# Start-up of the fused block: PSUM bank use and ordering of the warm-up, conditioning-column and lead projection matmuls

A Trainium2 kernel in Tile, reviewed for correctness before it was run.

## The reference

~~~python
import jax, jax.numpy as jnp
from jax import lax
import numpy as np
D_MODEL = 2048
BATCH = 1
SEQ = 256
DEPTH = 1
CHUNK = 64
CONV_W = 3
D_CONV = D_MODEL
N_HEADS = 16
N_KV_HEADS = 4
HEAD_DIM = 128
GROUP = N_HEADS // N_KV_HEADS
D_ATTN = N_HEADS * HEAD_DIM
D_KV = N_KV_HEADS * HEAD_DIM
IDX_HEADS = 16
IDX_DIM = 64
IDX_W_SCALE = (IDX_HEADS * IDX_DIM) ** -0.5
TOPK_MAX = 256
Q_BLOCK = 128
D_FF = 5632
ALPHA = (2.0 * DEPTH) ** 0.25
BETA = (8.0 * DEPTH) ** -0.25
LN_EPS = 1e-5
N_MOD = 6
_IN_SIZES = (D_CONV, D_CONV, D_CONV,
             D_ATTN, D_KV, D_KV,
             IDX_HEADS * IDX_DIM, IDX_DIM, IDX_HEADS,
             D_MODEL, D_MODEL)
D_IN = sum(_IN_SIZES)
kernel_name = "hybrid_shortconv_dsa_convffn_deepnorm_adaln"
def layer_norm(x, g, b):
    xf = x.astype(jnp.float32)
    mu = jnp.mean(xf, axis=-1, keepdims=True)
    var = jnp.mean(jnp.square(xf - mu), axis=-1, keepdims=True)
    y = (xf - mu) * lax.rsqrt(var + LN_EPS)
    return (y * g.astype(jnp.float32) + b.astype(jnp.float32)).astype(x.dtype)
def causal_dwconv(h, w):
    S = h.shape[1]
    hp = jnp.pad(h, ((0, 0), (CONV_W - 1, 0), (0, 0)))
    out = hp[:, 0:S] * w[0]
    for j in range(1, CONV_W):
        out = out + hp[:, j:j + S] * w[j]
    return out
def dsa_attention(q, k, v, q_idx, k_idx, w_idx):
    B, S = q.shape[0], q.shape[1]
    topk = min(TOPK_MAX, S // 4)
    nblk = S // Q_BLOCK
    key_pos = jnp.arange(S)
    f32 = jnp.float32
    k_idx32 = k_idx.astype(f32)
    def to_blocks(a):
        return jnp.swapaxes(a.reshape((B, nblk, Q_BLOCK) + a.shape[2:]), 0, 1)
    def block_fn(args):
        blk, qb, qib, wb = args
        q_pos = blk * Q_BLOCK + jnp.arange(Q_BLOCK)
        limit = (q_pos // CHUNK + 1) * CHUNK
        admissible = key_pos[None, :] < limit[:, None]
        dots = jnp.einsum('bqhd,bsd->bqhs', qib.astype(f32), k_idx32)
        score = jnp.einsum('bqh,bqhs->bqs', wb.astype(f32), jax.nn.relu(dots))
        score = jnp.where(admissible[None], score, -jnp.inf)
        _, sel = lax.top_k(score, topk)
        valid = sel < limit[None, :, None]
        ks = jax.vmap(lambda kb, ib: kb[ib])(k, sel)
        vs = jax.vmap(lambda vb, ib: vb[ib])(v, sel)
        qg = qb.reshape(B, Q_BLOCK, N_KV_HEADS, GROUP, HEAD_DIM)
        logits = jnp.einsum('bqngd,bqknd->bqngk', qg.astype(f32), ks.astype(f32)) * (HEAD_DIM ** -0.5)
        logits = jnp.where(valid[:, :, None, None, :], logits, -jnp.inf)
        p = jax.nn.softmax(logits, axis=-1)
        o = jnp.einsum('bqngk,bqknd->bqngd', p, vs.astype(f32))
        return o.reshape(B, Q_BLOCK, D_ATTN).astype(q.dtype)
    out = lax.map(block_fn, (jnp.arange(nblk), to_blocks(q), to_blocks(q_idx), to_blocks(w_idx)))
    return jnp.swapaxes(out, 0, 1).reshape(B, S, D_ATTN)
def setup_inputs(seed: int = 0) -> dict:
    key = jax.random.key(seed)
    ks = jax.random.split(key, 20)
    f32 = jnp.float32
    L = DEPTH
    def nrm(k, shape, scale):
        return jax.random.normal(k, shape, f32) * scale
    return {
        "x": nrm(ks[0], (BATCH, SEQ, D_MODEL), 1.0),
        "c": nrm(ks[1], (BATCH, D_MODEL), 1.0),
        "w_cond": nrm(ks[2], (L, D_MODEL, N_MOD * D_MODEL), 0.2 * D_MODEL ** -0.5),
        "b_cond": nrm(ks[3], (L, N_MOD * D_MODEL), 0.01),
        "w_in": nrm(ks[4], (L, D_MODEL, D_IN), D_MODEL ** -0.5),
        "conv_a": nrm(ks[5], (L, CONV_W, D_CONV), CONV_W ** -0.5),
        "idx_kn_g": 1.0 + nrm(ks[6], (L, IDX_DIM), 0.02),
        "idx_kn_b": nrm(ks[7], (L, IDX_DIM), 0.02),
        "w_a": nrm(ks[8], (L, D_CONV, D_MODEL), D_CONV ** -0.5),
        "w_b": nrm(ks[9], (L, D_ATTN, D_MODEL), D_ATTN ** -0.5),
        "w_o": nrm(ks[10], (L, D_MODEL, D_MODEL), BETA * D_MODEL ** -0.5),
        "ln1_g": 1.0 + nrm(ks[11], (L, D_MODEL), 0.02),
        "ln1_b": nrm(ks[12], (L, D_MODEL), 0.02),
        "w_up": nrm(ks[13], (L, D_MODEL, 2 * D_FF), D_MODEL ** -0.5),
        "conv_f": nrm(ks[14], (L, CONV_W, D_FF), CONV_W ** -0.5),
        "w_down": nrm(ks[15], (L, D_FF, D_MODEL), BETA * D_FF ** -0.5),
        "ln2_g": 1.0 + nrm(ks[16], (L, D_MODEL), 0.02),
        "ln2_b": nrm(ks[17], (L, D_MODEL), 0.02),
    }
def reference(x, c, w_cond, b_cond, w_in, conv_a, idx_kn_g, idx_kn_b, w_a, w_b, w_o,
              ln1_g, ln1_b, w_up, conv_f, w_down, ln2_g, ln2_b):
    B, S, D = x.shape
    offsets = [int(o) for o in np.cumsum(_IN_SIZES)[:-1]]
    c_act = jax.nn.silu(c)
    for l in range(DEPTH):
        mod = (jnp.einsum('bd,de->be', c_act, w_cond[l]) + b_cond[l])[:, None, :]
        sh_m, sc_m, g_m, sh_f, sc_f, g_f = jnp.split(mod, N_MOD, axis=-1)
        u = x * (1.0 + sc_m) + sh_m
        proj = jnp.einsum('bsd,de->bse', u, w_in[l])
        cb, cc, ch, q, k, v, qi, ki, wi, ga, gb = jnp.split(proj, offsets, axis=-1)
        y_a = cb * causal_dwconv(cc * ch, conv_a[l])
        ki = layer_norm(ki, idx_kn_g[l], idx_kn_b[l])
        y_b = dsa_attention(q.reshape(B, S, N_HEADS, HEAD_DIM),
                            k.reshape(B, S, N_KV_HEADS, HEAD_DIM),
                            v.reshape(B, S, N_KV_HEADS, HEAD_DIM),
                            qi.reshape(B, S, IDX_HEADS, IDX_DIM),
                            ki,
                            wi * IDX_W_SCALE)
        merged = (jax.nn.sigmoid(ga) * jnp.einsum('bsc,cd->bsd', y_a, w_a[l])
                  + jax.nn.sigmoid(gb) * jnp.einsum('bsc,cd->bsd', y_b, w_b[l]))
        mix_out = jnp.einsum('bsd,de->bse', merged, w_o[l])
        x = layer_norm(ALPHA * x + (1.0 + g_m) * mix_out, ln1_g[l], ln1_b[l])
        u = x * (1.0 + sc_f) + sh_f
        h_act, h_gate = jnp.split(jnp.einsum('bsd,df->bsf', u, w_up[l]), 2, axis=-1)
        h_act = causal_dwconv(h_act, conv_f[l])
        y = jnp.einsum('bsf,fd->bsd', jax.nn.gelu(h_act) * h_gate, w_down[l])
        x = layer_norm(ALPHA * x + (1.0 + g_f) * y, ln2_g[l], ln2_b[l])
    return x
_first_inputs = setup_inputs
def setup_inputs(seed=0):
    import zlib
    import numpy as np
    out = dict(_first_inputs(seed))
    spreads = {}
    factors = {'b_cond': 4.503,
     'idx_kn_g': 8.0,
     'idx_kn_b': 8.0,
     'ln1_g': 2.769,
     'ln1_b': 2.753,
     'ln2_g': 2.91,
     'ln2_b': 2.827}
    for name, (base, spread) in spreads.items():
        noise = np.random.default_rng([zlib.crc32(name.encode()), seed]).standard_normal(out[name].shape)
        drawn = base * np.exp(spread * noise) if base else spread * noise
        out[name] = __import__('jax').numpy.asarray(drawn.astype(out[name].dtype))
    for name, factor in factors.items():
        out[name] = (out[name] * factor).astype(out[name].dtype)
    return out
_narrow_inputs = setup_inputs
def setup_inputs(seed=0):
    out = dict(_narrow_inputs(seed))
    wider = {'idx_kn_g': 7.9, 'idx_kn_b': 9.12, 'ln2_g': 3.26, 'ln2_b': 3.27}
    for name, times in wider.items():
        mean = out[name].mean()
        out[name] = (mean + times * (out[name] - mean)).astype(out[name].dtype)
    return out
_drawn_inputs = setup_inputs
def setup_inputs(seed=0):
    import zlib
    import numpy as np
    out = dict(_drawn_inputs(seed))
    spreads = {}
    factors = {}
    for name, (base, spread) in spreads.items():
        noise = np.random.default_rng([zlib.crc32(name.encode()), seed]).standard_normal(out[name].shape)
        drawn = base * np.exp(spread * noise) if base else spread * noise
        out[name] = __import__('jax').numpy.asarray(drawn.astype(out[name].dtype))
    for name, factor in factors.items():
        out[name] = (out[name] * factor).astype(out[name].dtype)
    return out
~~~

## The kernel before

This version deadlocked:

~~~text
DeadlockException: Deadlock detected!
Tile lead_240 (needed by I-247, InstMatmult from kernel.py::249) is waiting for a slot of tag 'mm' of pool 'psum' (bufs=5); all of that tag's slots are held by cond_133, lead_225, lead_226, lead_239, warm_132.
Tile raw_418 (needed by I-419, InstDMACopy from kernel.py::87) is waiting for a slot of tag 'raw' (without tag= or offset=, a tile's tag is its name) of pool 'wts' (bufs=4); all of that tag's slots are held by raw_283, raw_394, raw_402, raw_405.
If the tiles on a line above must be live at the same time, raise bufs= for their tag or give some of them another tag.
  line 1105, in kernel: nc = build({n: v.shape for n, v in arrays.items()})
  line 1099, in build: with tile.TileContext(nc, schedule_with_timeline_sim=True) as tc:
~~~

Parts that the change does not touch are left out, as marked.

~~~python
from contextlib import ExitStack
import numpy as np
import concourse.bass as bass
import concourse.tile as tile
from concourse import mybir
from concourse._compat import with_exitstack
from concourse.masks import make_identity
F32 = mybir.dt.float32
F32R = mybir.dt.float32r
AF = mybir.ActivationFunctionType
ALU = mybir.AluOpType
AX = mybir.AxisListType
P = 128
D = 2048
S = 256
KB = D // P
NT = S // P
G4 = 4
DFF = 5632
NFF = DFF // P
FF1 = 24
HEADS, KVH, HD = 16, 4, 128
IH, IDIM = 16, 64
TOPK = 64
CHUNK = 64
EPS = 1e-5
ALPHA = 2.0 ** 0.25
LOGIT_SCALE = HD ** -0.5
IDX_SCALE = (IH * IDIM) ** -0.5
NEG = -3.0e38
TAKEN = -3.3e38
OFF = -1.0e37
NSEG = 16
SEGS = ((0, 2, 4, 10, 512), (0, 4, 10, 16, 512), (2, 4, 0, 10, 512), (4, 8, 0, 10, 512),
        (4, 8, 10, 16, 512), (8, 12, 10, 16, 512), (8, 16, 0, 8, 256), (8, 12, 8, 10, 512),
        (12, 16, 8, 16, 512))
AHEAD = 3
LOADS = 4
SMALL_BLOCKS = 6
WARM = (6, 8, 18, 8)
SMALL = 10
C_B, C_C, C_H, C_Q, C_K, C_V, C_QI, C_KI, C_GA, C_GB = (
    0, 2048, 4096, 6144, 8192, 8704, 9216, 10240, 10320, 12368)
class Step:
    def __init__(self, src, mm, after, width, cond, hold, by_hand):
        self.src, self.mm, self.after, self.width = src, mm, after, width
        self.cond, self.hold, self.by_hand = cond, hold, by_hand
        self.r = self.w = None
        self.small = False
class Load:
    def __init__(self, src, width, use, small=False):
        self.src, self.width, self.use, self.small = src, width, use, small
@with_exitstack
def hybrid_block(ctx: ExitStack, tc: tile.TileContext, t, out):
    nc = tc.nc
    PSUM = bass.MemoryType.PSUM
    const = ctx.enter_context(tc.tile_pool(name="const", bufs=1))
    wts = ctx.enter_context(tc.tile_pool(name="wts", bufs=1))
    acts = ctx.enter_context(tc.tile_pool(name="acts", bufs=1))
    tmp = ctx.enter_context(tc.tile_pool(name="tmp", bufs=1))
    psum = ctx.enter_context(tc.tile_pool(name="psum", bufs=1, space=PSUM))
    stream = []
    def step(src, mm=None, after=None, width=D, cond=0.0, hold=None, by_hand=False):
        s = Step(src, mm, after, width, cond, hold, by_hand)
        stream.append(s)
        return s
    def do(f, *a):
        stream.append(lambda: f(*a))
    def mark():
        m = object()
        stream.append(m)
        return m
    def row(ap, n0, n):
        return bass.AP(tensor=ap.tensor, offset=ap.offset + n0, ap=[[0, P], [1, n]])
    def act(name, dt=F32):
        return acts.tile([P, G4, S], dt, tag="act", bufs=25, name=name)
    def rows_tile(name):
        return acts.tile([P, NT, 512], F32, tag="act", bufs=25, name=name)
    def t1k(name):
        return tmp.tile([P, S], F32, tag="t1k", bufs=5, name=name)
    def bank(name):
        return psum.tile([P, 512], F32, tag="mm", bufs=5, name=name)
    def abank(name):
        return psum.tile([P, 512], F32, tag="at", bufs=3, name=name)
    def raw(src, width=D):
        r = wts.tile([P, D], F32, tag="raw", bufs=LOADS, name="raw")
        nc.sync.dma_start(r[:, :width], src)
        return r
    def upper(s, r):
        n = s.width
        hi = wts.tile([P, D], F32R, tag="hi", bufs=4, name="hi")
        nc.scalar.copy(hi[:, :n], r[:, :n])
        s.r, s.w = r, (hi,)
    def lower(s):
        n, r, (hi,) = s.width, s.r, s.w
        lo = wts.tile([P, D], F32R, tag="lo", bufs=4, name="lo")
        nc.vector.tensor_sub(lo[:, :n], r[:, :n], hi[:, :n].bitcast(F32))
        s.w = hi, lo
    def split(hi, lo, x):
        nc.scalar.copy(hi, x)
        nc.vector.tensor_sub(lo, x, hi.bitcast(F32))
    class Split:
        def __init__(self, name):
            self.name, self.tiles = name, []
        def pair(self, b):
            if b // 2 == len(self.tiles):
                self.tiles.append(acts.tile([P, 2, 2, S], F32R, tag="act", bufs=25, name=f"{self.name}{b}"))
            return self.tiles[b // 2]
        def parts(self, b):
            x = self.pair(b)
            return x[:, b % 2, 0, :], x[:, b % 2, 1, :]
        def both(self, b):
            return self.pair(b)[:, b % 2].rearrange("p a b -> p (a b)")
    def wstat(ps, w, x, m=P):
        hi, lo = w
        for k in range(KB):
            wh, wl = hi[:, k * m:(k + 1) * m], lo[:, k * m:(k + 1) * m]
            nc.tensor.matmul(ps, wh, x.both(k), start=k == 0, stop=k == KB - 1, skip_group_check=True)
            nc.tensor.matmul(ps[:, :S], wl, x.parts(k)[0], start=False, stop=k == KB - 1, skip_group_check=True)
    def total(dst, ps):
        nc.scalar.copy(dst, ps[:, S:])
        yield 2
        nc.vector.tensor_add(dst, dst, ps[:, :S])
    def xstat(ps, w, x, b0, n, first=False, last=False):
        s = slice(n * P, (n + 1) * P)
        hi, lo = w
        for i in range(G4):
            xh, xl = x.parts(b0 + i)
            o = slice(i * 512, (i + 1) * 512)
            a, z = first and i == 0, last and i == G4 - 1
            nc.tensor.matmul(ps, xh[:, s], hi[:, o], start=a, stop=False, skip_group_check=True)
            nc.tensor.matmul(ps, xh[:, s], lo[:, o], start=False, stop=False, skip_group_check=True)
            nc.tensor.matmul(ps, xl[:, s], hi[:, o], start=False, stop=z, skip_group_check=True)
    def xstat_halves(pair, w, x, b0, n, first=False, last=False):
        s = slice(n * P, (n + 1) * P)
        hi, lo = w
        for c, ps in enumerate(pair):
            for i in range(G4):
                xh, xl = x.parts(b0 + i)
                o = slice(i * 512 + c * 256, i * 512 + c * 256 + 256)
                nc.tensor.matmul(ps[:, :256], xh[:, s], hi[:, o], start=first and i == 0, stop=False,
                                 skip_group_check=True)
                nc.tensor.matmul(ps[:, :256], xh[:, s], lo[:, o], start=False, stop=False, skip_group_check=True)
                nc.tensor.matmul(ps[:, :256], xl[:, s], hi[:, o], start=False, stop=last and i == G4 - 1,
                                 skip_group_check=True)
            if last:
                yield c
    def row_of(cols, dst, g0=0):
        for g, x in enumerate(dst, g0):
            ps = abank("row")
            for i in range(4):
                k = 4 * g + i
                nc.tensor.transpose(ps[:, i * P:(i + 1) * P], cols[:, k:k + 1].to_broadcast([P, P]), ident)
            nc.scalar.copy(x, ps)
    def flat(x):
        return x.rearrange("p a b -> p (a b)")
    ends_, sides = [], []
    def spawn(work, threads=sides):
        threads.append([work, 1])
    def beside(work, *a):
        do(lambda: spawn(work(*a)))
    def hop(phase):
        for threads in (ends_, sides):
# ... lines 164 to 173 left out
    const_mhalf = const.tile([P, 1], F32)
    c_col = const.tile([P, KB], F32)
    ident = const.tile([P, P], F32)
    c_b = tmp.tile([P, D], F32, tag="row", name="c_b")
    bcond = const.tile([P, 6, KB], F32)
    mod = const.tile([P, 6, KB], F32)
    half_sums = const.tile([P, 2, 2], F32)
    lead_sums = const.tile([P, 8], F32)
    conv_a = const.tile([P, KB, 3], F32)
    conv_f = const.tile([P, NFF, 3], F32)
    ln1 = const.tile([P, 2, KB], F32)
    idx_gb = const.tile([P, 2, 2], F32)
# ... lines 186 to 196 left out
    def later_dot():
        return dot(*later.pop(0))
    u = Split("u")
    xt = {}
    def xload(g, a=0, b=G4):
        if g not in xt:
            xt[g] = act(f"xt{g}")
        nc.sync.dma_start(xt[g][:, a:b], t["x_t"][g][:, a:b])
    def modulate(k):
        g, i = divmod(k, G4)
        hi, lo = u.parts(k)
        shift, scale = mod[:, 0, k:k + 1], mod[:, 1, k:k + 1]
        x = xt[g][:, i, :]
        nc.scalar.activation(hi, x, AF.Identity, scale=scale, bias=shift)
        if k > 0:
            nc.scalar.activation(x, x, AF.Identity, scale=scale, bias=shift)
            nc.gpsimd.tensor_sub(lo, x, hi.bitcast(F32))
    def half_dot(p, k, h):
        def use(r):
            nc.vector.scalar_tensor_tensor(
                r, r, 1.0, c_b[:, h * 1024:(h + 1) * 1024], op0=ALU.mult, op1=ALU.mult,
                accum_out=half_sums[:, p, h:h + 1])
        return Load(t["w_cond"][p * KB + k][:, h * 1024:(h + 1) * 1024], 1024, use, True)
    def half_sum(k):
        nc.vector.tensor_add(half_sums[:, :, 0], half_sums[:, :, 0], bcond[:, :2, k])
        nc.vector.tensor_add(mod[:, :2, k], half_sums[:, :, 0], half_sums[:, :, 1])
    def modulated(k):
        g, i = divmod(k, G4)
        small = k < SMALL_BLOCKS
        items = [half_dot(p, k, h) for p in range(2) for h in range(2)] if small else [dot(0, k), dot(1, k)]
        if i == 2 and g < 3:
            items.insert(0, lambda: xload(g + 1))
        def make():
            yield 2
            modulate(k)
        def end():
            if small:
                half_sum(k)
            else:
                nc.vector.tensor_add(mod[:, :2, k], mod[:, :2, k], bcond[:, :2, k])
            spawn(make())
        return items + [end]
    qi, kT, q = [act(f"qi{g}") for g in range(2)], act("kT"), [act(f"q{g}") for g in range(4)]
    vt = rows_tile("v")
    cc, ch = [[rows_tile(f"{x}{g}") for g in range(4)] for x in ("cc", "ch")]
    dst = qi + [kT, vt] + q + [x for pair in zip(cc, ch) for x in pair]
    assert len(dst) == NSEG
    by_token = [3, *range(8, NSEG)]
    def seg_blocks(ps, w, k, i, n, c, first, last):
        hi, lo = w
        xh, xl = u.parts(k)
        a = slice(i * n + c * P, i * n + (c + 1) * P)
        nc.tensor.matmul(ps, hi[:, a], xh, start=first, stop=False, skip_group_check=True)
        nc.tensor.matmul(ps, hi[:, a], xl, start=False, stop=False, skip_group_check=True)
        nc.tensor.matmul(ps, lo[:, a], xh, start=False, stop=last, skip_group_check=True)
    def seg_tokens(ps, w, k0, k1, n, first=True, last=True):
        hi, lo = w
        for m in range(NT):
            s = slice(m * P, (m + 1) * P)
            for k in range(k0, k1):
                xh, xl = u.parts(k)
                a = slice((k - k0) * n, (k - k0 + 1) * n)
                nc.tensor.matmul(ps[m], xh[:, s], hi[:, a], start=first and k == k0, stop=False)
                nc.tensor.matmul(ps[m], xh[:, s], lo[:, a], start=False, stop=False)
                nc.tensor.matmul(ps[m], xl[:, s], hi[:, a], start=False, stop=last and k == k1 - 1)
    def seg_unit(sg, u, half, w, ps, first, last):
        k0, k1, _, _, n = SEGS[sg]
        if u in by_token:
            f = [ps[0], ps[1]] if n == 512 else [ps[0][:, :256], ps[0][:, 256:]]
            seg_tokens(f, w, k0, k1, n, first, last)
            return
        for c in range(n // P):
            for k in range(k0, k1):
                seg_blocks(ps[c // 2][:, c % 2 * S:(c % 2 + 1) * S], w, k, k - k0, n, c,
                           first and k == k0 and c % 2 == 0, last and k == k1 - 1)
    def seg_end(u, half, ps, keep):
        x = dst[u]
        for h, p in enumerate(ps):
            if half is not None and u in by_token:
                y, p = x[:, :, half * 256:(half + 1) * 256], p.rearrange("p (a b) -> p a b", a=2)
            else:
                b = h if half is None else half
                y = flat(x)[:, b * 512:(b + 1) * 512]
            if keep:
                nc.scalar.copy(y, p)
            else:
                nc.vector.tensor_add(y, y, p)
    made = [2]
    def blocks(to):
        items = [x for k in range(made[0], to) for x in modulated(k)]
        made[0] = max(to, made[0])
        return items
    def segments(sgs, u0, u1, to=0, late=1, each=None, then=None):
        n = SEGS[sgs[0]][4]
        units = [(u, h) for u in range(u0, u1) for h in ((None,) if n == 512 else (0, 1))]
        items, n0, at = blocks(to), 0, 0
        for i, (u, half) in enumerate(units):
            ps = []
            for sg in sgs:
                k0, k1, ua, _, _ = SEGS[sg]
                def mm(w, sg=sg, u=u, half=half, ps=ps):
                    if sg == sgs[0]:
                        ps += [bank("s") for _ in range(n // 256)]
                    seg_unit(sg, u, half, w, ps, sg == sgs[0], sg == sgs[-1])
                def after(u=u, half=half, ps=ps):
                    seg_end(u, half, ps, SEGS[sgs[0]][0] == 0)
                    if then:
                        then(u)
                    return
                    yield
                j = u - ua if half is None else 2 * (u - ua) + half
                x = step(t[f"w_s{sg}"][j], mm, after if sg == sgs[-1] else None, (k1 - k0) * n)
                x.small = sg == 0
                at += 1
                n1 = len(items) * at // (len(units) * len(sgs) - late)
                stream.extend(items[n0:n1])
                n0 = n1
            if each:
                each(i)
    lead_ps = []
    def lead_mm(k, w):
        hi, lo = w
        for j in range(4):
            if k == 0:
                lead_ps.append([(bank if 2 * j + i < 5 else abank)("lead") for i in range(2)])
            ps = lead_ps[j]
            a = slice(j * 512, (j + 1) * 512)
            if j in by_token:
                seg_tokens(ps, (hi[:, a], lo[:, a]), k, k + 1, 512, k == 0, k == 1)
                continue
            for c in range(4):
                seg_blocks(ps[c // 2][:, c % 2 * S:(c % 2 + 1) * S], w, k, j, 512, c,
                           k == 0 and c % 2 == 0, k == 1)
    def lead_split(r, w, j):
        a = slice(j * 512, (j + 1) * 512)
        nc.scalar.copy(w[0][:, a], r[:, a])
        nc.vector.tensor_sub(w[1][:, a], r[:, a], w[0][:, a].bitcast(F32))
    def first():
        make_identity(nc, ident)
        nc.sync.dma_start(c_col, t["c"])
        nc.sync.dma_start(bcond, t["b_cond"])
        nc.scalar.activation(c_col, c_col, AF.Silu)
        nc.gpsimd.tensor_scalar_add(bcond[:, 1:3], bcond[:, 1:3], 1.0)
        nc.gpsimd.tensor_scalar_add(bcond[:, 4:], bcond[:, 4:], 1.0)
        nc.vector.memset(mhalf, -0.5)
        nc.vector.memset(idx_gb, 0.0)
        ct = flat(act("cond"))
        cond = {(p, h): flat(act("cond")) for p, h in ((0, 0), (1, 0), (1, 1))}
        pieces = [(0, 0, 0, 1024), (1, 0, 0, 1024), (1, 1, 0, 512), (1, 1, 512, 1024)]
        for i, (p, h, a, b) in enumerate(pieces):
            if i == 1:
                nc.sync.dma_start(ct, t["w_c01"][0])
            nc.sync.dma_start(cond[p, h][:, a:b], t["w_cond"][p * KB][:, h * 1024 + a:h * 1024 + b])
        r = wts.tile([P, D], F32, tag="raw", bufs=LOADS, name="raw")
        nc.sync.dma_start(r[:, :512], t["w_l"][0][:, :512])
        xload(0, 0, 1)
        for j in range(1, 4):
            nc.sync.dma_start(r[:, j * 512:(j + 1) * 512], t["w_l"][0][:, j * 512:(j + 1) * 512])
        xload(0, 1, G4)
        warm, cs = bank("warm"), bank("cond")
        def keep_warm(n, x):
            for _ in range(n):
                nc.tensor.transpose(warm[:, :P], x, ident)
        keep_warm(WARM[0], ident)
        for g in range(4):
            ps = (bank if g == 3 else abank)("row")
            for i in range(4):
                nc.tensor.transpose(ps[:, i * P:(i + 1) * P],
                                    c_col[:, 4 * g + i:4 * g + i + 1].to_broadcast([P, P]), ident)
            (nc.vector.tensor_copy if g % 2 else nc.scalar.copy)(c_b[:, g * 512:(g + 1) * 512], ps)
        keep_warm(WARM[1], ident)
        for k in range(8):
            nc.tensor.matmul(cs[:, :1], ct[:, k * P:(k + 1) * P], c_col[:, 8 + k:9 + k], start=k == 0, stop=k == 7)
        keep_warm(1, cond[1, 1][:, -P:])
        keep_warm(WARM[2], ident)
        shift = lead_sums[:, 5:6]
        nc.scalar.copy(shift, cs[:, :1])
        for i, (p, h, a, b) in enumerate(pieces):
            x = cond[p, h][:, a:b]
            nc.vector.scalar_tensor_tensor(
                x, x, 1.0, c_b[:, h * 1024 + a:h * 1024 + b], op0=ALU.mult, op1=ALU.mult,
                accum_out=lead_sums[:, i:i + 1])
        nc.gpsimd.tensor_add(shift, shift, bcond[:, 0, 0:1])
        nc.vector.tensor_add(lead_sums[:, 4:5], lead_sums[:, 2:3], lead_sums[:, 3:4])
        nc.vector.tensor_add(mod[:, :2, 0], lead_sums[:, :2], lead_sums[:, 5:3:-1])
        nc.vector.tensor_add(mod[:, 1:2, 0], mod[:, 1:2, 0], bcond[:, 1, 0:1])
        w = [[wts.tile([P, D], F32R, tag=x, bufs=4, name=x) for x in ("hi", "lo")] for _ in range(2)]
        nc.scalar.copy(w[0][0][:, :512], r[:, :512])
        modulate(0)
        x, (xh, xl) = xt[0][:, 0, :], u.parts(0)
        xm = t1k("xm")
        nc.vector.tensor_scalar(xm, x, mod[:, 1, 0:1], mod[:, 0, 0:1], op0=ALU.mult, op1=ALU.add)
        nc.vector.tensor_sub(xl, xm, xh.bitcast(F32))
        nc.vector.tensor_sub(w[0][1][:, :512], r[:, :512], w[0][0][:, :512].bitcast(F32))
        leads.extend([r, w, keep_warm, cs])
    leads = []
    def second():
        r, w = leads[:2]
        for j in range(1, 4):
            lead_split(r, w[0], j)
        lead_mm(0, w[0])
    def second_col(r):
        cs = leads[3]
        for k in range(8):
            nc.tensor.matmul(cs[:, :1], r[:, k * P:(k + 1) * P], c_col[:, 8 + k:9 + k], start=k == 0, stop=k == 7)
    def second_sum():
        nc.vector.tensor_copy(half_sums[:, 0, 1:2], leads[3][:, :1])
        half_sum(1)
    def third(q):
        w = leads[1]
        leads[2](WARM[3], ident)
        modulate(1)
        for j in range(4):
            lead_split(q, w[1], j)
        lead_mm(1, w[1])
    def lead_ends():
        for j in range(4):
            for h in range(2):
                nc.scalar.copy(flat(dst[j])[:, h * 512:(h + 1) * 512], lead_ps[j][h])
    def constants():
        nc.sync.dma_start(conv_a, t["conv_a"])
        nc.sync.dma_start(conv_f, t["conv_f"])
        nc.sync.dma_start(ln1, t["ln1_cols"])
        for j in range(2):
            nc.sync.dma_start(idx_gb[64 * j:64 * j + 64, j, :], t["idx_gb"])
    do(first)
    do(second)
    stream.append(half_dot(0, 1, 0))
    stream.append(Load(t["w_c01"][1], 1024, second_col, True))
    stream.extend(half_dot(1, 1, h) for h in range(2))
    do(second_sum)
    stream.append(Load(t["w_l"][1], D, third))
    stream.extend(["split", "split"])
    stream.extend(blocks(3))
    do(lead_ends)
    segments((0,), 4, 10, 4, 2)
    do(constants)
    segments((1,), 10, 16, 8, 2)
    segments((2, 3), 0, 10, 12)
    def conv3(dst, x, w):
        for j in (1, 2):
            nc.vector.scalar_tensor_tensor(
                dst[:, j:], x[:, :S - j], w[:, 2 - j:3 - j], dst[:, j:], op0=ALU.mult, op1=ALU.add)
    off = []
    def rstd(dst, var):
        nc.vector.tensor_scalar_add(dst, var, EPS)
        nc.gpsimd.tensor_tensor(dst, dst, mhalf, op=ALU.pow)
    def indexer():
        yield 3
        zz = tmp.tile([P, NT, 2, P], F32, tag="rl", bufs=3, name="zz")
        nc.vector.memset(zz, 0.0)
        kiT = tmp.tile([P, 2, S], F32, tag="kiT", name="kiT")
        wi = tmp.tile([P, NT, IH], F32, tag="wi", name="wi")
        ps = abank("kwT")
        for n in range(NT):
            nc.tensor.transpose(ps[:, n * 256:n * 256 + 80], kw[:80, n * P:(n + 1) * P], ident[:80, :80])
        yield 1
        mvs, rss = [], []
        for n in range(NT):
            pn = ps[:, n * 256:n * 256 + 80]
            nc.scalar.activation(wi[:, n, :], pn[:, 64:80], AF.Copy, scale=IDX_SCALE)
            st = tmp.tile([P, 6], F32, tag="st6", bufs=2, name="st")
            mv = tmp.tile([P, 2], F32, tag="mv", bufs=2, name="mv")
            rs = tmp.tile([P, 1], F32, tag="rs", bufs=2, name="rs")
            nc.vector.bn_stats(st, pn[:, :64])
            nc.vector.bn_aggr(mv, st)
            rstd(rs, mv[:, 1:2])
            mvs.append(mv)
            rss.append(rs)
        yield 2
        for n in range(NT):
            for j in range(2):
                nc.vector.tensor_scalar(
                    zz[:, n, j, 64 * j:64 * j + 64], ps[:, n * 256:n * 256 + 64], mvs[n][:, 0:1], rss[n],
                    op0=ALU.subtract, op1=ALU.mult)
        yield 1
        yield 3
        pz = abank("kiT")
        for j in range(2):
            for n in range(NT):
                a = slice(j * S + n * P, j * S + (n + 1) * P)
                nc.tensor.transpose(pz[:, a], zz[:, n, j, :], ident)
        yield 1
        for j in range(2):
            nc.vector.tensor_scalar(
                kiT[:, j, :], pz[:, j * S:(j + 1) * S], idx_gb[:, j, 0:1], idx_gb[:, j, 1:2],
                op0=ALU.mult, op1=ALU.add)
        while not scored[0]:
            yield 1
        yield 3
        for n in range(NT):
            nk = (n + 1) * P
            per = 512 // nk
            sc = tmp.tile([P, S], F32, tag="sc", bufs=2, name="sc")[:, :nk]
            for h0 in range(0, IH, 2 * per):
                pd = []
                for h1 in (h0, h0 + per):
                    pd.append(abank("dots"))
                    for i in range(per):
                        h = h1 + i
                        nc.tensor.matmul(
                            pd[-1][:, i * nk:(i + 1) * nk], qi[h // 8][:, h // 2 % 4, n * P:(n + 1) * P],
                            kiT[:, h % 2, :nk], start=True, stop=True)
                yield 1
                rls = []
                for ps in pd:
                    rls.append(tmp.tile([P, 512], F32, tag="rl", bufs=3, name="rl"))
                    nc.scalar.activation(rls[-1], ps, AF.Relu)
                yield 2
                for i in range(2 * per):
                    h = h0 + i
                    r = rls[i // per][:, i % per * nk:(i % per + 1) * nk]
                    if h == 0:
                        nc.vector.tensor_scalar_mul(sc, r, wi[:, n, 0:1])
                    else:
                        nc.vector.scalar_tensor_tensor(
                            sc, r, wi[:, n, h:h + 1], sc, op0=ALU.mult, op1=ALU.add)
                yield 3
            scores.append(sc)
        for n in range(NT):
            nk = (n + 1) * P
            sc = scores[n]
            yield 2
            nc.vector.memset(sc[:CHUNK, nk - CHUNK:], NEG)
            m8 = tmp.tile([P, 8], F32, tag="m8", bufs=2, name="m8")
            for i in range(TOPK // 8):
                nc.vector.max(m8, sc)
                nc.vector.match_replace(sc, m8, sc, TAKEN)
                if i % (3 if n == 0 else 2) == 1:
                    yield 2
            nc.vector.tensor_scalar(sc, sc, TAKEN, OFF, op0=ALU.not_equal, op1=ALU.mult)
            off.append(sc)
    scored, scores, o = [0], [], []
    def attend(g, n):
        nk = (n + 1) * P
        per = 512 // nk
        if n == 0:
            o.append(act(f"o{g}"))
        yield 3
        lg = flat(act("lg"))[:, :4 * nk].rearrange("p (a b) -> p a b", a=4)
        pl = []
        for h0 in range(0, 4, per):
            pl.append(abank("lg"))
            for i in range(per):
                nc.tensor.matmul(
                    pl[-1][:, i * nk:(i + 1) * nk], q[g][:, h0 + i, n * P:(n + 1) * P],
                    kT[:, g, :nk], start=True, stop=True)
        yield 1
        for ps, h0 in zip(pl, range(0, 4, per)):
            nc.vector.scalar_tensor_tensor(
                lg[:, h0:h0 + per, :], ps.rearrange("p (a b) -> p a b", a=per), LOGIT_SCALE,
                off[n][:, None, :].to_broadcast([P, per, nk]), op0=ALU.mult, op1=ALU.add)
        mx = tmp.tile([P, 4], F32, tag="mx", bufs=2, name="mx")
        nc.vector.tensor_reduce(mx, lg, axis=AX.X, op=ALU.max, negate=True)
        yield 2
        sm = tmp.tile([P, 4], F32, tag="sm", bufs=2, name="sm")
# ... lines 553 to 561 left out
        for k in range(n + 1):
            pt.append(abank("pT"))
            for i in range(4):
                nc.tensor.transpose(pt[-1][:, i * P:(i + 1) * P], lg[:, i, k * P:(k + 1) * P], ident)
        yield 1
        pTs = []
        for ps in pt:
            pTs.append(tmp.tile([P, 512], F32, tag="rl", bufs=3, name="pT"))
# ... lines 570 to 586 left out
    def kw_mm(w):
        kws.append(bank("kw"))
        wstat(kws[0][:80], w, u, 80)
    kw = t1k("kw")
    step(t["w_ki"], kw_mm, lambda: total(kw[:80], kws[0][:80]), KB * 80)
    def meanwhile(j):
# ... lines 593 to 595 left out
        if j == 3:
            do(lambda: ends_.append([qi_there(), 1]))
    def qi_there():
        scored[0] = 1
# ... lines 600 to 603 left out
    def convolve(g):
# ... lines 605 to 607 left out
        for h in range(2):
            yield 3
            pt = bank("pz")
            for i in range(2):
                for n in range(NT):
                    c = (2 * h + i) * P
                    nc.tensor.transpose(pt[:, i * S + n * P:i * S + (n + 1) * P], cc[g][:, n, c:c + P], ident)
            yield 1
            for i in range(2):
# ... lines 617 to 628 left out
    for j in range(KB):
        ps = []
        def mm(w, ps=ps):
            ps.append(bank("cb"))
            wstat(ps[0], w, u)
        def after(j=j, ps=ps):
# ... lines 635 to 641 left out
            nc.vector.tensor_sub(lo, y, hi.bitcast(F32))
        step(t["w_in"][j], mm, after, cond=0.1)
    def columns(name, w, c, x, each):
        ps = []
        for g in range(4):
            def mm(w, g=g):
                if g == 0:
                    ps.extend([bank(name), bank(name)])
                for n in range(NT):
                    xstat(ps[n], w, x, g * G4, n, g == 0, g == 3)
            def after():
# ... lines 653 to 655 left out
                yield
            step(t[w][c * 4 + g], mm, after if g == 3 else None, cond=0.75)
    def gated(c, x, gate, w, m):
        sg = []
# ... lines 660 to 678 left out
    def merged(c):
# ... lines 680 to 684 left out
        for h in range(2):
            for i in range(2):
                for n in range(NT):
                    b = (2 * h + i) * P
                    nc.tensor.transpose(pts[h][:, i * S + n * P:i * S + (n + 1) * P], m[:, n, b:b + P], ident)
        yield 1
        for h in range(2):
# ... lines 692 to 703 left out
    ab = const.tile([P, 2, KB], F32)
    st = tmp.tile([P, NT, 8, 6], F32, tag="stats", bufs=1, name="st1")
    u2 = Split("u2")
    def gate_rows():
        gm.extend(flat(x)[:, h * 512:(h + 1) * 512] for x in (act("gm"), act("gm")) for h in range(2))
        row_of(mod[:, 2, :], gm)
    def residual(c):
# ... lines 711 to 720 left out
    def moments(st, n):
        mv = tmp.tile([P, 2], F32, tag="mv", bufs=2, name="mv")
        rs = tmp.tile([P, 1], F32, tag="rs", bufs=2, name="rs")
# ... lines 724 to 726 left out
    def offset(mean, rs):
        off = tmp.tile([P, 1], F32, tag="nmr", bufs=2, name="nmr")
        nc.vector.scalar_tensor_tensor(off, mean, -1.0, rs, op0=ALU.mult, op1=ALU.mult)
        return off
    def rows_after(f, c, pm, *a):
        for n in range(NT):
            f(c, n, pm[n], *a)
            yield 2
    do(gate_rows)
    for c in range(4):
        do(residual, c)
        pm = []
        for g in range(4 if c < 3 else 1):
            def mm(w, c=c, g=g, pm=pm):
                if g == 0:
                    pm += [bank("m0"), bank("m1")] + [bank("m2")] * (c == 3)
                xstat(pm[0], w, mg, g * G4, 0, g == 0, g == 3)
                if c < 3:
# ... lines 745 to 747 left out
            step(t["w_o"][c * 4 + g], mm,
                 (lambda c=c, pm=pm: rows_after(gated_rows, c, pm)) if g == 3 else None, cond=0.3)
    conditioned(4)
    def gains():
        nc.vector.tensor_mul(ab[:, 0, :], ln1[:, 0, :], mod[:, 4, :])
        nc.vector.tensor_mul(ab[:, 1, :], ln1[:, 1, :], mod[:, 4, :])
        nc.vector.tensor_add(ab[:, 1, :], ab[:, 1, :], mod[:, 3, :])
    do(gains)
    po = pm
    ends = [step(t["w_o"][12 + g]) for g in (1, 2, 3)]
# ... lines 758 to 764 left out
    def turned_rows(n, g, ps):
        for i in range(G4):
            nc.tensor.transpose(ps[:, i * P:(i + 1) * P], v[g][:, n, i * P:(i + 1) * P], ident)
    def modulated2(n, g, ps):
        x = tmp.tile([P, G4, P], F32, tag="rl", bufs=3, name="u2")
# ... lines 770 to 811 left out
    def first_norm2():
        pts = [abank("zT"), abank("zT"), abank("zT"), bank("zT")]
        for g in range(4):
            turned_rows(0, g, pts[g])
# ... lines 816 to 833 left out
        normed(1, rs, off1, (2, 3))
        fp.extend([bank("ha"), bank("hg")])
        for k in range(KB):
            for j in range(2):
                up_hi(j, k, 0)
        pts = [abank("zT") for _ in range(3)]
        for g in range(3):
            turned_rows(1, g, pts[g])
        fp.append(bank("ha"))
        for k in range(KB):
            up_hi(2, k, 0)
# ... lines 845 to 865 left out
    stream.append(Load(firsts[0].src, D, lambda r: (upper(firsts[0], r), lower(firsts[0]))))
    do(first_norm)
    for s_ in firsts[1:]:
        stream.append(Load(s_.src, D, lambda r, s_=s_: upper(s_, r)))
    do(first_norm2)
    normed_mark = mark()
    stream.append("split")
# ... lines 873 to 882 left out
    st2 = tmp.tile([P, NT, 8, 6], F32, tag="stats2", bufs=1, name="st2")
# ... lines 884 to 893 left out
    def channel(h, f, f0, hold):
        pa, pg, y = [], [], []
        def mm_a(w):
            pa.append(bank("ha"))
            wstat(pa[0], w, u2)
        def after_a():
# ... lines 900 to 908 left out
        def mm_g(w):
            pg.append(bank("hg"))
            wstat(pg[0], w, u2)
        def after_g():
# ... lines 913 to 922 left out
        if f == 0:
            do(lambda: (pa.append(fp[0]), pg.append(fp[1]), spawn(after_a(), ends_)))
            second_g.append(after_g)
        elif f == 1:
            do(lambda: (pa.append(fp[2]), spawn(after_a(), ends_)))
            step(t["w_up"][NFF + f], mm_g, after_g, cond=0.37, hold=hold)
            do(lambda: spawn(second_g[0](), ends_))
        else:
            step(t["w_up"][f], mm_a, after_a, cond=0.37, hold=hold)
            step(t["w_up"][NFF + f], mm_g, after_g, cond=0.37, hold=hold)
    second_g = []
    def down_rows(c, n, p, half, a0=0, a1=512):
        a = slice(a0, a1)
        x = v[c][:, n, a]
        y = tmp.tile([P, 512], F32, tag="rl", bufs=3, name="yd")[:, :a1 - a0]
# ... lines 938 to 944 left out
    def second_gate():
        row_ = tmp.tile([P, D], F32, tag="row", name="gf")
        gf.extend(row_[:, g * 512:(g + 1) * 512] for g in range(4))
        row_of(mod[:, 5, :], gf)
    def ln2_load(c):
# ... lines 950 to 952 left out
    for half, (f0, f1) in enumerate(((0, FF1), (FF1, NFF))):
        h = Split(f"h{half}")
        for f in range(f0, f1):
            channel(h, f, f0, normed_mark)
            if half == 0 and f in (4, 7, 10, 13):
                do(ln_load, (f - 4) // 3)
            if half == 0 and f in (6, 9, 12, 15):
                do(ln_apply, (f - 6) // 3)
        if half == 0:
            conditioned(5)
            do(second_gate)
        else:
            for c in range(4):
                do(ln2_load, c)
        ng = (f1 - f0) // G4
        for c in range(4):
            pm = []
            final = half == 1 and c == 3
            for g in range(ng - 3 if final else ng):
                def mm(w, g=g, pm=pm, h=h, ng=ng, final=final):
                    if g == 0:
                        pm += [bank("y0"), bank("y1")] + [bank("y2")] * final
                    xstat(pm[0], w, h, g * G4, 0, g == 0, g == ng - 1)
                    if final:
# ... lines 977 to 981 left out
            if final:
                last = [step(t["w_down"][c * (NFF // G4) + f0 // G4 + g]) for g in range(ng - 3, ng)]
                def finish(pm=pm, h=h, ng=ng):
# ... lines 985 to 991 left out
                    output(1)
                do(finish)
    steps = [s for s in stream if isinstance(s, Step)]
    order, passed, at, credit = [], set(), 0, 0.0
# ... lines 996 to 1005 left out
    for s in stream:
# ... lines 1007 to 1017 left out
        else:
# ... lines 1019 to 1022 left out
            if later:
                credit += s.cond
                if credit >= 1.0:
                    credit -= 1.0
# ... lines 1027 to 1093 left out
def build(shapes):
    import concourse.bacc as bacc
    nc = bacc.Bacc("TRN2", target_bir_lowering=False, num_devices=1, dynamic_dma_scratch_size=512)
    t = {n: nc.dram_tensor(f"in_{n}", list(s), F32, kind="ExternalInput").ap() for n, s in shapes.items()}
    out = nc.dram_tensor("out", [S, D], F32, kind="ExternalOutput").ap()
# ... lines 1099 to 1108 left out
~~~

## The change

The opening phase computes the first two modulated blocks of `u` and starts the first four projection segments ("lead") on them while the weights stream in. To relieve PSUM, the warm-up and first conditioning banks now end with `first()`, and `second_col` allocates its own bank for the second block's conditioning column. The fourth lead unit, with its weight split, moves to after that column, so only three units are open when the column is computed. The last warm-up burst is dropped.

~~~diff
--- before.py
+++ after.py
@@ -36,9 +36,9 @@
         (12, 16, 8, 16, 512))
 AHEAD = 3
 LOADS = 4
 SMALL_BLOCKS = 6
-WARM = (6, 8, 18, 8)
+WARM = (6, 8, 18)
 SMALL = 10
 C_B, C_C, C_H, C_Q, C_K, C_V, C_QI, C_KI, C_GA, C_GB = (
     0, 2048, 4096, 6144, 8192, 8704, 9216, 10240, 10320, 12368)
 class Step:
@@ -313,11 +313,11 @@
                 n0 = n1
             if each:
                 each(i)
     lead_ps = []
-    def lead_mm(k, w):
+    def lead_mm(k, w, units=range(4)):
         hi, lo = w
-        for j in range(4):
+        for j in units:
             if k == 0:
                 lead_ps.append([(bank if 2 * j + i < 5 else abank)("lead") for i in range(2)])
             ps = lead_ps[j]
             a = slice(j * 512, (j + 1) * 512)
@@ -387,25 +387,25 @@
         xm = t1k("xm")
         nc.vector.tensor_scalar(xm, x, mod[:, 1, 0:1], mod[:, 0, 0:1], op0=ALU.mult, op1=ALU.add)
         nc.vector.tensor_sub(xl, xm, xh.bitcast(F32))
         nc.vector.tensor_sub(w[0][1][:, :512], r[:, :512], w[0][0][:, :512].bitcast(F32))
-        leads.extend([r, w, keep_warm, cs])
+        leads.extend([r, w])
     leads = []
     def second():
         r, w = leads[:2]
-        for j in range(1, 4):
+        for j in range(1, 3):
             lead_split(r, w[0], j)
-        lead_mm(0, w[0])
+        lead_mm(0, w[0], range(3))
     def second_col(r):
-        cs = leads[3]
+        cs = bank("cond")
         for k in range(8):
             nc.tensor.matmul(cs[:, :1], r[:, k * P:(k + 1) * P], c_col[:, 8 + k:9 + k], start=k == 0, stop=k == 7)
-    def second_sum():
-        nc.vector.tensor_copy(half_sums[:, 0, 1:2], leads[3][:, :1])
-        half_sum(1)
+        nc.vector.tensor_copy(half_sums[:, 0, 1:2], cs[:, :1])
+        r, w = leads
+        lead_split(r, w[0], 3)
+        lead_mm(0, w[0], (3,))
     def third(q):
         w = leads[1]
-        leads[2](WARM[3], ident)
         modulate(1)
         for j in range(4):
             lead_split(q, w[1], j)
         lead_mm(1, w[1])
@@ -423,9 +423,9 @@
     do(second)
     stream.append(half_dot(0, 1, 0))
     stream.append(Load(t["w_c01"][1], 1024, second_col, True))
     stream.extend(half_dot(1, 1, h) for h in range(2))
-    do(second_sum)
+    do(half_sum, 1)
     stream.append(Load(t["w_l"][1], D, third))
     stream.extend(["split", "split"])
     stream.extend(blocks(3))
     do(lead_ends)
~~~

## The check

The check is the build for the chip, then a run in the instruction-level simulator with its race detector on. The run must end, and the outputs must be finite and agree with the reference within bounds. The ways it can end:

A. it passes
B. a data race: two accesses to the same memory (SBUF, PSUM or DRAM) that nothing orders, a PSUM bank conflict among them
C. a semaphore race: a wait that different increments can meet, or an increment or clear that is not ordered with a wait and can change what the wait sees
D. deadlock or hang: instructions wait on each other for ever, whether the build finds the cycle, the simulator stops, or the run times out
E. NaN or inf turns up in an output or on the way
F. wrong values: finite, but they differ from the reference by more than the check allows
G. a read of memory that was never written or still holds another tile's data, or an access out of bounds
H. the build refuses the kernel: no space, an operand or instruction that the hardware rules do not allow, or a check of the builder such as low-precision accumulation
I. the chip stops the program with an error

## The review, before the run

**PSUM slots (highest risk).** `bank` has five slots (`tag="mm", bufs=5`) and `abank` has three (`tag="at", bufs=3`).

- In `first()`, `warm` and `cs` take two mm slots, and row `g == 3` takes a third. All three now end inside `first()`. `warm` has no accessor after the last `keep_warm`, `cs` ends at `nc.scalar.copy(shift, cs[:, :1])`, and the row ends at its copy. The two tiles that held slots in the earlier report are therefore gone, and all five mm slots come free.
- `second()` calls `lead_mm(0, w[0], range(3))`. The choice `(bank if 2 * j + i < 5 else abank)` gives j=0 indices 0 and 1 (mm, mm), j=1 indices 2 and 3 (mm, mm), and j=2 indices 4 and 5 (mm, at). Three units thus take **five mm slots and one at slot**. Deferring unit 3 frees only at slots, because its indices 6 and 7 were always `abank`.
- `second_col` then runs `cs = bank("cond")`, which asks for a sixth mm slot.

**Can a lead bank be released first?** Each lead tile is written again by `lead_mm(1, w[1])` in `third` and read by `nc.scalar.copy(..., lead_ps[j][h])` in `lead_ends`. A slot comes back only after its last accessor. The chain behind that accessor is:

1. The `lead_ends` copies need the `lead_mm(1)` matmuls.
2. Those matmuls read `u.parts(1)`, whose high part is written by `modulate(1)`.
3. `modulate(1)` reads `mod[:, 0, 1:2]`, written by `half_sum(1)`.
4. `half_sum(1)` reads `half_sums[:, 0, 1:2]`, written by `nc.vector.tensor_copy(half_sums[:, 0, 1:2], cs[:, :1])`.
5. That `cs` is the tile waiting for a slot.

The cycle is closed. It is a true data dependency, so reordering ready work cannot break it.

**Can `cond` get its slot before the fifth lead bank?** First writes within a tag follow code order, and `do(second)` precedes `Load(t["w_c01"][1], 1024, second_col, True)` in the stream. The old report's numbering agrees. From `warm_132` and `cond_133`, counting the instructions of `first()` and the six splits of `second()` lands on `lead_225`, leaving no room for the column's eight matmuls ahead of it. All five lead first writes need only `w[0]` and `u.parts(0)`, so they proceed and take the slots.

The build should report `cond` waiting on tag `mm` with five `lead` tiles holding it. Stalled `raw` or small loads may be listed as a consequence. Using `abank("cond")` would have fitted: one at slot is held by unit 2, `cond` takes the second, and unit 3 takes the third plus `cond`'s slot after its copy.

**Checked and found safe.**
- `leads` now holds two items, and both `r, w = leads[:2]` and `r, w = leads` match that.
- In `second_col` the parameter `r` is rebound only after its last matmul, so `lead_split(r, w[0], 3)` reads the first weight tile as intended.
- Columns 1536 to 2047 of `w[0]` are split before `lead_mm(0, w[0], (3,))` reads them.
- `lead_ps` is appended in order 0, 1, 2, then 3, so `lead_mm(1)` and `lead_ends` index correctly.
- Unit 3 uses two at slots; unit 2 holds one, and the row tiles are done. That is exactly three.
- `do(half_sum, 1)` follows both `half_dot(1, 1, h)` loads and the column copy.
- `WARM[3]` has no remaining reader in the code shown.
- Accumulation flags are unchanged: each lead bank starts at k=0, c even, and ends at k=1.
- Removing warm-up transposes affects only the clock, not values.

**Least trusted place:** `cs = bank("cond")` in `second_col`.

Chances: A 3%, B 0.5%, C 0.5%, D 94%, E 0.3%, F 0.7%, G 0.4%, H 0.5%, I 0.1%.

Forecast: D.

## The result

The version deadlocked.

~~~text
DeadlockException: Deadlock detected!
Tile cond_290 (needed by I-291, InstMatmult from kernel.py::401) is waiting for a slot of tag 'mm' of pool 'psum' (bufs=5); all of that tag's slots are held by lead_223, lead_224, lead_237, lead_238, lead_251.
Tile raw_398 (needed by I-399, InstDMACopy from kernel.py::87) is waiting for a slot of tag 'raw' (without tag= or offset=, a tile's tag is its name) of pool 'wts' (bufs=4); all of that tag's slots are held by raw_124, raw_273, raw_387, raw_395.
If the tiles on a line above must be live at the same time, raise bufs= for their tag or give some of them another tag.
  line 1105, in kernel: nc = build({n: v.shape for n, v in arrays.items()})
  line 1099, in build: with tile.TileContext(nc, schedule_with_timeline_sim=True) as tc:
~~~

## The repair

A later version passed the same check. Against the failing version:

~~~diff
--- before.py
+++ after.py
@@ -311,20 +311,18 @@
                 n1 = len(items) * at // (len(units) * len(sgs) - late)
                 stream.extend(items[n0:n1])
                 n0 = n1
             if each:
                 each(i)
     lead_ps = []
     def lead_mm(k, w, units=range(4)):
         hi, lo = w
         for j in units:
-            if k == 0:
-                lead_ps.append([(bank if 2 * j + i < 5 else abank)("lead") for i in range(2)])
             ps = lead_ps[j]
             a = slice(j * 512, (j + 1) * 512)
             if j in by_token:
                 seg_tokens(ps, (hi[:, a], lo[:, a]), k, k + 1, 512, k == 0, k == 1)
                 continue
             for c in range(4):
                 seg_blocks(ps[c // 2][:, c % 2 * S:(c % 2 + 1) * S], w, k, j, 512, c,
                            k == 0 and c % 2 == 0, k == 1)
     def lead_split(r, w, j):
@@ -383,26 +381,27 @@
         w = [[wts.tile([P, D], F32R, tag=x, bufs=4, name=x) for x in ("hi", "lo")] for _ in range(2)]
         nc.scalar.copy(w[0][0][:, :512], r[:, :512])
         modulate(0)
         x, (xh, xl) = xt[0][:, 0, :], u.parts(0)
         xm = t1k("xm")
         nc.vector.tensor_scalar(xm, x, mod[:, 1, 0:1], mod[:, 0, 0:1], op0=ALU.mult, op1=ALU.add)
         nc.vector.tensor_sub(xl, xm, xh.bitcast(F32))
         nc.vector.tensor_sub(w[0][1][:, :512], r[:, :512], w[0][0][:, :512].bitcast(F32))
         leads.extend([r, w])
+        lead_ps.extend([(bank if 2 * j + i < 5 else abank)("lead") for i in range(2)] for j in range(4))
     leads = []
     def second():
         r, w = leads[:2]
         for j in range(1, 3):
             lead_split(r, w[0], j)
         lead_mm(0, w[0], range(3))
     def second_col(r):
-        cs = bank("cond")
+        cs = lead_ps[3][1]
         for k in range(8):
             nc.tensor.matmul(cs[:, :1], r[:, k * P:(k + 1) * P], c_col[:, 8 + k:9 + k], start=k == 0, stop=k == 7)
         nc.vector.tensor_copy(half_sums[:, 0, 1:2], cs[:, :1])
         r, w = leads
         lead_split(r, w[0], 3)
         lead_mm(0, w[0], (3,))
     def third(q):
         w = leads[1]
         modulate(1)
~~~

## Which parts matter

Each of these was run through the same check:

- only the part of the repair at lines 320 to 321 (from `if k == 0:`) of the failing version: was refused by the build ("IndexError: list index out of range /   line 1041, in hybrid_block: x() /   line 68, in <lambda>: stream.append(lambda: f(*a))")
- only the part of the repair at lines 392 to 392 (from `leads = []`) of the failing version: deadlocked, as before
- only the part of the repair at lines 399 to 399 (from `cs = bank("cond")`) of the failing version: was refused by the build ("IndexError: list index out of range /   line 1105, in kernel: nc = build({n: v.shape for n, v in arrays.items()}) /   line 1100, in build: hybrid_block(tc, t, out)")
- the repair without its part at lines 320 to 321 (from `if k == 0:`) of the failing version: passed the check
- the repair without its part at lines 392 to 392 (from `leads = []`) of the failing version: was refused by the build ("IndexError: list index out of range /   line 1041, in hybrid_block: x() /   line 68, in <lambda>: stream.append(lambda: f(*a))")
- the repair without its part at lines 399 to 399 (from `cs = bank("cond")`) of the failing version: deadlocked, as before

## Why

**The fault.** `cs = bank("cond")` in `second_col` asks for a sixth bank of a tag that has five slots, `tag="mm", bufs=5`, while all five are held by tiles that cannot end before it.

**Code order.** `do(second)` stands in the stream before `Load(t["w_c01"][1], 1024, second_col, True)`, so the holders come first.

1. `warm`, the first `cs` and one `row` tile use mm slots, but in this version all three end inside `first()`. All five slots come free.
2. `second()` runs `lead_mm(0, w[0], range(3))`. The choice `(bank if 2 * j + i < 5 else abank)` gives indices 0 to 4 to mm and index 5 to `at`.
3. A blocks unit at one k issues 4 × 3 = 12 matmuls. Two tile numbers and twelve instructions make a step of 14, so the units start at 223, 237 and 251. The message's holders are `lead_223` and `lead_224` (unit 0), `lead_237` and `lead_238` (unit 1), and `lead_251` (first bank of unit 2).
4. `second_col` comes later with `cond_290`, whose first write is the matmul two lines below `cs = bank("cond")`.

**The wait.** `cond_290` waits for a lead bank. The lead banks are written again in `third` and last read in `lead_ends`. `third` calls `modulate(1)`, which reads `mod` column 1. `half_sum(1)` computes that column from `half_sums[:, 0, 1:2]`, which is copied from `cs`. So the lead banks wait for `cond`, and `cond` waits for a lead bank. The scheduler's reordering cannot break this: tiles of one tag are first written in code order, so the five leads come before `cond`, and each link from the lead banks back to `cs` is a data dependency.

The change removed the earlier holders `warm_132` and `cond_133`, but put a new mm request behind the five leads. Deferring unit 3 did not relieve the mm tag, since its indices 6 and 7 were always `abank`.

**The repair.** Two parts matter together:

- `lead_ps.extend(...)` at the end of `first()` creates all four pairs of tile objects early. This takes no slot, because a slot is given at the first write. It only makes `lead_ps[3]` exist when the column needs it.
- `cs = lead_ps[3][1]` puts the column in unit 3's second bank, index 7, an `at` tile. `at` then holds indices 5, 6 and 7, which is exactly its three slots, and mm gets no sixth request.

This is a cure. The column is copied out by `nc.vector.tensor_copy(half_sums[:, 0, 1:2], cs[:, :1])` before `lead_mm(0, w[0], (3,))` starts its own group in that bank. That group's first matmul has `start` set and covers all 512 columns, so the old column leaves nothing behind.

**What the part runs decide.**

- With only the early creation, the kernel deadlocked as before, since the sixth mm request remained.
- With only the new `cs`, the build stopped with an `IndexError`, since `lead_ps` then has three entries.
- Without the removal of `if k == 0:` and its `append`, the repair passed. Those appends only add tiles at indices past 3 that nothing uses, so their removal is tidying.

**The `raw` line.** `raw_398` also waits. Counting back from `warm_132` of the earlier report, `raw_124` is the first weight tile `r` of `first()`; its last read, `lead_split(r, w[0], 3)`, now sits in `second_col` after the column. The repair leaves `LOADS = 4` alone and passes, so this line was a consequence. The evidence does not settle which loads the other `raw` tiles belong to, nor why that split had not already run.

## On a chip

The build stops with an exception, so no program reaches a chip. The cycle is nonetheless real in the code: with five mm slots the column's matmul could never start, and the Trainium skill's page "Debugging Trainium Hangs" lists an unsatisfiable set of dependencies as a cause of hangs. That a chip would hang here is not run.

## The review in hindsight

The review named the line, the mechanism and the letter. The deciding step was counting slots by tag: "Three units thus take **five mm slots and one at slot**", followed by the remark that unit 3's indices "were always `abank`". That showed the deferral to be useless for the mm tag.

It then asked whether any lead bank could be released first and followed the values from `lead_ends` back through `modulate(1)` and `half_sum(1)` to `cs`, which closed the cycle. It also checked that the leads are first written before the column, by instruction numbers taken from the earlier report. That count fits the new message: one `lead_split` fewer before the leads is two instructions, and `lead_225` became `lead_223`.

Its suggested `abank("cond")` is not run. The repair that passed likewise moves the column to the `at` tag, though by borrowing unit 3's bank. One bullet is loose: "each lead bank starts at k=0, c even" describes units 0 to 2, while unit 3 goes through `seg_tokens`, which starts each bank at its first matmul of k=0. This did not touch the verdict.

## What to carry to other kernels

When a change shortens the life of some tiles to cure a slot deadlock, recount every tag from the first write of each tile, and check which tag the deferred or newly requested tiles really use. For each new request on a full tag, follow the holders' last accessors back through the data; if every holder's path leads to the waiting tile and the holders are first written earlier in the code, the scheduler's reordering cannot help: change the code order or the tag, or raise its `bufs=` if there is space. Before a short-lived result borrows the bank of a later accumulation group, check that no group is open in that bank, that the result is copied out before the later group's first write, and that the later group's first matmul in each quadrant of the bank sets `start`.
